# A change to a kernel

A Trainium2 kernel in Tile. Each change is traced through the code before it is run; then its result is given, and at the end why.

## The inputs

From the reference program:

~~~python
D_MODEL = 1024
BATCH = 1
SEQ = 256
DEPTH = 2
GRID_W = 64
CTX_LEN = 256
N_MIXERS = 3
RMS_EPS = 1e-6
ADA_CHUNKS = 6
D_RNN = D_MODEL
RG_BLOCK_W = 256
RG_BLOCKS = D_RNN // RG_BLOCK_W
CONV_WIDTH = 4
CONV_PAD = (2, 1)
LRU_C = 8.0
NA_HEAD_DIM = 64
NA_HEADS = D_MODEL // NA_HEAD_DIM
NA_ROWS_MAX = 8
NA_COLS = 16
FT_GROUPS = 4
FT_GROUP_W = D_MODEL // FT_GROUPS
D_FF = 7 * D_MODEL // 2
N_EXPERTS = 8
TOP_K = 2
kernel_name = "hybrid_rglru_natten_fnet_moe_dit"
_drawn_inputs = setup_inputs
def setup_inputs(seed: int = 0) -> dict:
    key = jax.random.key(seed)
    ks = jax.random.split(key, 32)
    (n_a, n_b, n_c), n_dense, n_moe = _layer_counts(DEPTH)
    d = D_MODEL
    def nrm(k, shape, s):
        return jax.random.normal(k, shape, jnp.float32) * s
    u = jax.random.uniform(ks[11], (n_a, 2, D_RNN), jnp.float32, 0.9, 0.999)
    a0 = u ** (1.0 / LRU_C)
    rg_lambda = jnp.log(a0) - jnp.log1p(-a0)
    return {
        "x": nrm(ks[0], (BATCH, SEQ, d), 1.0),
        "c": nrm(ks[1], (BATCH, d), 1.0),
        "ctx": nrm(ks[2], (BATCH, CTX_LEN, d), 1.0),
        "c_ctx": nrm(ks[3], (d,), 1.0),
        "ada_w": nrm(ks[4], (DEPTH, d, ADA_CHUNKS * d), 0.5 * d ** -0.5),
        "ada_b": nrm(ks[5], (DEPTH, ADA_CHUNKS * d), 0.02),
        "norm_g": 1.0 + nrm(ks[6], (DEPTH, 2, d), 0.1),
        "rg_w_in": nrm(ks[7], (n_a, d, 2 * D_RNN), d ** -0.5),
        "rg_conv_w": nrm(ks[8], (n_a, CONV_WIDTH, D_RNN), CONV_WIDTH ** -0.5),
        "rg_conv_b": nrm(ks[9], (n_a, D_RNN), 0.02),
        "rg_wa": nrm(ks[10], (n_a, 2, RG_BLOCKS, RG_BLOCK_W, RG_BLOCK_W), RG_BLOCK_W ** -0.5),
        "rg_ba": nrm(ks[12], (n_a, 2, D_RNN), 0.02),
        "rg_wi": nrm(ks[13], (n_a, 2, RG_BLOCKS, RG_BLOCK_W, RG_BLOCK_W), RG_BLOCK_W ** -0.5),
        "rg_bi": nrm(ks[14], (n_a, 2, D_RNN), 0.02),
        "rg_lambda": rg_lambda,
        "rg_w_out": nrm(ks[15], (n_a, D_RNN, d), D_RNN ** -0.5),
        "na_w_qkv": nrm(ks[16], (n_b, d, 3 * d), d ** -0.5),
        "na_q_g": 1.0 + nrm(ks[17], (n_b, NA_HEAD_DIM), 0.1),
        "na_k_g": 1.0 + nrm(ks[18], (n_b, NA_HEAD_DIM), 0.1),
        "na_rpb": nrm(ks[19], (n_b, NA_HEADS, 2 * NA_ROWS_MAX - 1, 2 * NA_COLS - 1), 0.1),
        "na_w_o": nrm(ks[20], (n_b, d, d), d ** -0.5),
        "ft_w_out": nrm(ks[21], (n_c, d, d), d ** -0.5),
        "ffn_w_gu": nrm(ks[22], (n_dense, d, 2 * D_FF), d ** -0.5),
        "ffn_w_down": nrm(ks[23], (n_dense, D_FF, d), D_FF ** -0.5),
        "moe_router": nrm(ks[24], (n_moe, d, N_EXPERTS), d ** -0.5),
        "moe_w_gu": nrm(ks[25], (n_moe, N_EXPERTS, d, 2 * D_FF), d ** -0.5),
        "moe_w_down": nrm(ks[26], (n_moe, N_EXPERTS, D_FF, d), D_FF ** -0.5),
    }
def setup_inputs(seed=0):
    import zlib
    import numpy as np
    out = dict(_drawn_inputs(seed))
    spreads = {}
    factors = {'rg_ba': 8.0, 'rg_bi': 8.0, 'na_q_g': 8.0, 'na_k_g': 8.0, 'na_rpb': 28.758}
    for name, (base, spread) in spreads.items():
        noise = np.random.default_rng([zlib.crc32(name.encode()), seed]).standard_normal(out[name].shape)
        drawn = base * np.exp(spread * noise) if base else spread * noise
        out[name] = jnp.asarray(drawn.astype(out[name].dtype))
    for name, factor in factors.items():
        out[name] = (out[name] * factor).astype(out[name].dtype)
    return out
~~~

## The kernel

This version passes the check below. Parts that the changes do not touch are left out, as marked.

~~~python
from contextlib import ExitStack
from functools import partial
import numpy as np
import concourse.bass as bass
import concourse.tile as tile
from concourse import bacc as _bacc
from concourse import mybir
from concourse.bass import ds
from concourse.bass_utils import run_bass_kernel_spmd
F32 = mybir.dt.float32
F32R = mybir.dt.float32r
I32 = mybir.dt.int32
AF = mybir.ActivationFunctionType
OP = mybir.AluOpType
AX = mybir.AxisListType
PSUM = bass.MemoryType.PSUM
P = 128
D = 1024
KT = D // P
T = 256
NT = 2 * T
FF = 3584
FT = FF // P
NE = 8
HEADS = 16
# ... lines 26 to 46 stand in the diff
            self.q.dma_start(r[:, :width], src)
            self.t[self.dma] = [r, None, None, pool]
            self.dma += 1
    def _split(self, n):
        self._dma()
        while self.spl < min(n, self.dma):
# ... lines 53 to 71 stand in the diff
        self.raw += self.whole
        self.whole = []
        self._split(i + self.split)
        assert self.spl > i
# ... lines 76 to 81 stand in the diff
        return r[:, :w]
def build(tc, a, out):
    nc = tc.nc
    with tc.tile_pool(name="k", bufs=1) as kp, tc.tile_pool(name="raw", bufs=4) as rawp, \
            tc.tile_pool(name="hi", bufs=2) as hip, tc.tile_pool(name="lo", bufs=2) as lop, \
            tc.tile_pool(name="sm", bufs=4) as sp, tc.tile_pool(name="xp", bufs=8) as xp, tc.tile_pool(name="ps", bufs=8, space=PSUM) as pp, ExitStack() as stack:
        up = stack.enter_context(tc.tile_pool(name="u", bufs=NU))
        def X(name, dt=F32):
            t = xp.tile([P, 512], dt, name=name, tag="x")
            return t
        def U(name, dt=F32):
            nonlocal up
            t = up.tile([P, 512], dt, name=name, tag="u")
            return t
        def PS(name):
            t = pp.tile([P, 512], F32, name=name, tag="p")
            return t
        def small(name, shape, dt=F32):
            t = sp.tile(shape, dt, name=name)
            return t
        act, tt, stt, ts = nc.scalar.activation, nc.vector.tensor_tensor, nc.vector.scalar_tensor_tensor, nc.vector.tensor_scalar
        mm = nc.tensor.matmul
        def mm3(ps, wl, wr, first, last):
            (lh, ll), (rh, rl) = wl, wr
            mm(ps, lhsT=lh, rhs=rh, start=first, stop=False)
# ... lines 107 to 113 stand in the diff
        cst = kp.tile([P, 4, P], F32, name="cst")
        ones, ident, tri, iota = (cst[:, i] for i in range(4))
        cT = kp.tile([P, KT, 2], F32, name="cT")
        cz = kp.tile([P, KT, 32], F32, name="cz")
        mod = kp.tile([P, 2, 6, KT, 2], F32, name="mod")
        A = kp.tile([P, 4, KT, 2], F32, name="A")
        rt = kp.tile([P, KT, NE], F32, name="rt")
        zp = [kp.tile([P, 2, T + 4], F32, name=f"zp{i}", tag=f"s{i}") for i in range(2)]
        qz = [kp.tile([P, 2, T], F32R, name=f"qz{i}", tag=f"s{i + 2}") for i in range(2)]
        def col(i, n=1):
            return cols[:, i:i + n]
# ... lines 125 to 144 stand in the diff
        for q in range(4):
            for i in range(7):
                order.append(("up", 7 * q + i))
                if i == 0 and q:
                    order.append(("down", q - 1))
        order.append(("down", 3))
        left = list(range(24))
# ... lines 152 to 160 stand in the diff
                for j in range(4):
# ... lines 162 to 168 stand in the diff
            add("wv", a["w_v"][i])
        for i in range(4):
            add("wo", a["w_o"][i])
# ... lines 172 to 175 left out
                if e or c:
                    for i in range(2):
                        add("mdown", a["m_down"][e if c else e - 1, 2 * ((c - 1) % 7) + i])
# ... lines 179 to 184 stand in the diff
            nc.sync.dma_start(t, a["xT"][:, k])
            x.append(t)
# ... lines 187 to 202 stand in the diff
                acc = small("acc", [P, 1])
                scr = U("scr")
                nc.vector.tensor_tensor_reduce(scr, raw[:, :512], scb[:, v, :512], 1.0, adab[:, l, c, f:f + 1],
                                               op0=OP.mult, op1=OP.add, accum_out=acc)
                scr = U("scr")
                nc.vector.tensor_tensor_reduce(scr, raw[:, 512:], scb[:, v, 512:], 1.0, acc,
                                               op0=OP.mult, op1=OP.add, accum_out=mod[:, l, c, f, v:v + 1])
        def set_A(n, f0, f1, vs=slice(0, 2)):
            l, i = divmod(n, 2)
            nv = vs.stop - vs.start
            g = cols[:, C_G + n * KT + f0:C_G + n * KT + f1].unsqueeze(2).to_broadcast([P, f1 - f0, nv])
            stt(A[:, n, f0:f1, vs], mod[:, l, 3 * i + 1, f0:f1, vs], 1.0, g, op0=OP.add, op1=OP.mult)
# ... lines 215 to 368 stand in the diff
                nc.gpsimd.tensor_tensor(i, i, z[f], op=OP.mult)
                t = U("th")
                c = d * KT + f
                act(t, e, AF.Tanh, scale=c4[:, c:c + 1])
                act(e, e, AF.Exp, scale=cm8[:, c:c + 1])
# ... lines 374 to 384 stand in the diff
                else:
# ... lines 386 to 407 stand in the diff
            ps = ada_ps[g]
            for k in range(4 * (n % 2), 4 * (n % 2) + 4):
                raw = W.get("ada0c")
                for j in range(4):
                    mm(ps[32 * j:32 * j + 32, :], lhsT=cz[:, k], rhs=raw[:, 512 * j:512 * j + 512], start=k == 0, stop=k == KT - 1,
                       tile_position=(0, 32 * j), skip_group_check=True)
            if n % 2 == 0:
                return
            s = U("adas")
            act(s, ps, AF.Copy)
            pm = PS("pm")
            for i in range(4):
                mm(pm[:, 8 * i:8 * i + 8], lhsT=s[:, P * i:P * i + P], rhs=col(C_SEL8, 8), start=True, stop=True)
            pv = pm[:, :32].rearrange("p (i c h v) -> p c h i v", i=4, c=2, h=2)
            for c in range(2):
# ... lines 423 to 478 stand in the diff
                ps = PS("po")
                for k in range(KT):
                    o = k * 256 + m * P
# ... lines 482 to 503 stand in the diff
                    w2 = W.get("up")
                    pg, pu = PS("pg"), PS("pu")
                    for ps, o in ((pg, 0), (pu, P)):
                        for k in range(KT):
                            mm3(ps, [w[:, k * 256 + o:k * 256 + o + P] for w in w2], hs[k], k == 0, k == KT - 1)
# ... lines 509 to 516 left out
                if ada_left and i >= 1:
                    raw = W.get("ada1")
# ... lines 519 to 521 left out
                    if c == 1 and f == 6:
                        set_A(2, 0, KT)
                    if c == 4 and f == 6:
                        set_A(3, 0, KT, slice(1, 2))
            else:
                if i == 3:
# ... lines 528 to 533 stand in the diff
                        ps = PS("pd")
                        for k in range(7):
                            o = k * 256 + m * P
                            mm3(ps, [w[:, o:o + P] for w in w2], hf[7 * i + k], k == 0, k == 6)
# ... lines 538 to 564 stand in the diff
                ps = PS("pk")
                for k in range(KT):
                    o = k * 256 + m * P
                    mm3(ps, [w[:, o:o + P] for w in w2], hs[k], k == 0, k == KT - 1)
                pk.append(ps)
        kraw, qraw, sqs = [], [], []
        pss = PS("ssk")
        for f in range(KT):
            t = X("kraw")
            act(t, pk[f], AF.Copy)
            sq = U("sq")
# ... lines 576 to 580 left out
        act(s, pss, AF.Sqrt, scale=1.0 / 64, bias=col(C_EPS))
        nc.vector.reciprocal(rk, s)
        psq = PS("ssq")
        for j in range(4):
            w2 = W.get("wq")
# ... lines 586 to 601 left out
        ts(qg8, col(C_QG), 0.125, None, op0=OP.mult)
# ... lines 603 to 611 left out
        ks, biases, scores, probs, pts, vs, os_ = {}, {}, {}, {}, {}, [[None] * 2 for _ in range(4)], {}
# ... lines 613 to 657 left out
        def turned(h):
            pr = probs.pop(h)
            pts[h] = []
            for j in range(2):
                ps = PS("ptt")
                for kk in range(2):
                    for qt in range(2):
                        o = kk * T + qt * P
                        nc.tensor.transpose(ps[:, o:o + P], pr[qt][0][:, (2 * j + kk) * P:(2 * j + kk + 1) * P], ident)
                pts[h].append(ps)
# ... lines 668 to 728 left out
        up = stack.enter_context(tc.tile_pool(name="m", bufs=NM))
        W.raw += [stack.enter_context(tc.tile_pool(name="raw2", bufs=NR))] * NR
        W.hi += [stack.enter_context(tc.tile_pool(name="hi2", bufs=2))] * 2
        W.lo += [stack.enter_context(tc.tile_pool(name="lo2", bufs=2))] * 2
        W.split, W.third = 4, 7
# ... lines 734 to 744 left out
        nrm = Norm(3, (1,))
        pl = [PS("pl") for _ in range(2)]
        def project(d, w2):
            ps = PS("po")
            for k in range(KT):
                o = k * 256 + (d % 2) * P
                mm3(ps[:, :T], [w[:, o:o + P] for w in w2], (os_[k][:, :T], os_[k][:, T:]), k == 0, k == KT - 1)
# ... lines 752 to 758 stand in the diff
            for q in range(2):
                mm(pl[q][:, :NE], lhsT=t[:, q * P:(q + 1) * P], rhs=rt[:, d], start=d == 0, stop=d == KT - 1)
                nc.tensor.transpose(ps[:, q * P:(q + 1) * P], t[:, q * P:(q + 1) * P], ident)
            for q in range(2):
                act(ht[q][d // 4][:, (d % 4) * P:(d % 4 + 1) * P], ps[:, q * P:(q + 1) * P], AF.Copy)
        rs = kp.tile([P, 4], F32, name="rs")
        xa = {}
        for d in range(KT):
            if d % 2 == 0:
                W.split = 4 if d < 6 else 3
                w2 = W.get("wo")
# ... lines 770 to 774 left out
        W.split = 4
# ... lines 776 to 781 left out
        gates = kp.tile([P, 2, NE], F32, name="gates")
# ... lines 783 to 786 left out
        wk = U("wk")[:, :2 * NE * NE].rearrange("p (q e o) -> p q e o", q=2, e=NE)
# ... lines 788 to 790 left out
        tt(wk2, lo_, le, op=OP.is_equal)
        tt(wk, lo_, le, op=OP.is_gt)
        tt(wk2, wk2, a_lt(cols, NE).unsqueeze(1).to_broadcast([P, 2, NE, NE]), op=OP.mult)
        tt(wk, wk, wk2, op=OP.add)
        nc.vector.tensor_reduce(rank, wk, axis=AX.X, op=OP.add)
        rank = rank.rearrange("p q e -> p (q e)")
        ts(sel, rank, 2.0, None, op0=OP.is_lt)
        ps = PS("pp")
# ... lines 799 to 802 left out
        ts(posf, rank, 2.0, BIG, op0=OP.is_ge, op1=OP.mult)
# ... lines 804 to 878 left out
        def down_chunk(weights, turned, py, c, back=None, y=None, between=None):
# ... lines 880 to 900 left out
        def gated(p, back, y):
            hi = U("yhi", F32R)
            lo = U("ylo", F32R)
            act(hi, p, AF.Copy, scale=back[1])
            stt(lo, p, back[1], hi.bitcast(F32), op0=OP.mult, op1=OP.subtract)
            y.append((hi, lo))
# ... lines 907 to 1027 left out
def add_expert(add, up, down, e):
# ... lines 1029 to 1032 left out
    for c in range(7):
        if c < 6:
            for i in range(4):
                add("mup", src(up, 4 * (c + 1) + i))
        for i in range(2):
            add("mdown", src(down, 2 * c + i))
# ... lines 1039 to 1045 stand in the diff
}
def _rows(w):
    k, n = w.shape
    return w.reshape(k // P, P, n).transpose(1, 0, 2)
def _pairs(w, step=256):
# ... lines 1051 to 1055 left out
def _kloc(rpb):
# ... lines 1057 to 1062 left out
    ri = np.where(inside, r[None] - r[:, None] + rmax - 1, 0)
# ... lines 1064 to 1066 left out
def _layout(x, c, ctx, c_ctx, ada_w, ada_b, norm_g, rg_w_in, rg_conv_w, rg_conv_b, rg_wa, rg_ba, rg_wi, rg_bi, rg_lambda,
            rg_w_out, na_w_qkv, na_q_g, na_k_g, na_rpb, na_w_o, ffn_w_gu, ffn_w_down, moe_router, moe_w_gu, moe_w_down):
    f = np.float32
    o = {}
    o["xT"] = np.concatenate([ctx[0], x[0]], 0).reshape(NT, KT, P).transpose(2, 1, 0)
# ... lines 1072 to 1087 stand in the diff
    o["router"] = _rows(moe_router[0])
    head = 2 * np.arange(KT)[None, :, None] + (np.arange(P) // 64)[:, None, None]
    sel = (head == np.arange(P)[None, None]).astype(f)
    o["selS"] = sel.reshape(P, 2, 512)
# ... lines 1092 to 1098 stand in the diff
    o["w_xz"] = wi[:, :768].reshape(4, 2, P, 768).transpose(0, 2, 1, 3).reshape(4, P, 1536)
    o["w_xzb"] = _pairs(wi[:, 768:1024])[0]
    o["w_gz"] = _pairs(wi[:, 1024:])
    g = np.stack([rg_wa[0], rg_wi[0]], 1)
    o["w_gate"] = g.reshape(2, 2, 4, 2, P, 256).transpose(2, 4, 0, 1, 3, 5).reshape(4, P, 2048)
    o["w_out"] = _pairs(rg_w_out[0])
    up = ffn_w_gu[0].reshape(KT, P, 2, FT, P)
# ... lines 1106 to 1134 left out
~~~

## The check

Each version is built for the chip and then run in the instruction-level simulator with its race detector on. The run must end, and the outputs must be finite and agree with the reference within bounds. A version can fail by a data race, a semaphore race, a deadlock, NaN or inf, wrong values, a read of memory that it has not written, or a refusal by the build. The simulator fills memory that was never written with NaN and refuses most reads of bytes that still belong to an earlier tile. Tile gives a tile its slot at its first write; tiles of one tag take their slots in the order in which the code first writes them, while other ready work may be reordered; a deadlock over slots is found when the kernel is built. The race detector takes semaphore waits and drains, with what follows from them, as order. Queue order serves between TensorE's matmuls and transposes, except in the row-tile case below; on another engine it does not order a compute instruction's write after an earlier compute instruction's read, whatever the distance. It also counts as data races, when nothing orders them, two engines on one PSUM bank and 32-partition quadrant, reads included; two matmuls from different row tiles of one tiling mode into one bank and quadrant; and two Pool instructions in which different Q7 cores both read or both write the same 16 partitions, the cores being counted from each operand's start partition. A wait on an engine's compute instruction covers its earlier compute instructions. Most reads of SBUF or PSUM bytes last written under another tensor's name are refused, padding included.

## Change 1, to the kernel above

~~~diff
--- before.py
+++ after.py
@@ -26,21 +26,32 @@
 EPS = 1e-6
 BIG = 4096.0
 C_ADAB, C_G, C_CW, C_CB, C_BA, C_BI, C_LAM, C_QG, C_KG, C_EPS = 0, 96, 128, 160, 168, 184, 200, 216, 217, 218
-C_SEL4, C_SEL8 = 219, 223
+C_SEL2, C_SEL8 = 219, 223
 C_LT = 231
 NCOL = C_LT + 64
 GENERAL = True
 MANUAL = True
 STEPS = [('operands', 4), ('score', 3), ('maxima', 3), ('exps', 2), ('turned', 1), ('values', 0), ('values_split', -1),
          ('normed', 2), ('turned_split', 1), ('scaled', 2)]
+STOP = False
+SPLIT_MODE = 'poolhi'
+MAN = False
+MIXER = "decay0 in0 conv0 conv1 zsplit0 gz0 conv2 conv3 conv4 conv5 conv6 conv7 zsplit1 ada0 gate0 gelu0 gz1 ada1 coef0 gelu1 scan0 zsplit2 gate1 gated0 gz2 coef1 gelu2 scan1 zsplit3 gate2 gated1 ada2 coef2 scan2 gate3 gated2 gz3 coef3 scan3 gelu3 gated3 ada3"
 NU, NM, NR, LEAD = 51, 8, 7, 3
+class Cut:
+    def __init__(self, parts):
+        self.parts = parts
+    def __getitem__(self, at):
+        o = at[1].start or 0
+        return self.parts[o // 512][:, o % 512:at[1].stop - o // 512 * 512]
 class Weights:
     def __init__(self, nc, raw, hi, lo, plan, q, split):
         self.nc, self.raw, self.hi, self.lo, self.plan, self.q, self.split = nc, list(raw), hi, lo, plan, q, split
         self.i = self.dma = self.spl = 0
         self.t, self.whole, self.third = {}, [], 0
+        self.end = len(plan)
     def _dma(self):
-        while self.raw and self.dma < len(self.plan):
+        while self.raw and self.dma < self.end:
             key, src, width, split = self.plan[self.dma]
             pool = self.raw.pop(0)
             r = pool.tile([P, 2048], F32, name="raw", tag="raw")
@@ -53,19 +64,34 @@
             key, src, width, split = self.plan[self.spl]
             if split:
                 t = self.t[self.spl]
+                if split == "cut":
+                    t[1], t[2] = (Cut([self.part("w", F32R) for _ in range(4)]) for _ in range(2))
+                    for j in range(0, 2048, 512):
+                        s = slice(j, j + 512)
+                        self.nc.scalar.activation(t[1][:, s], t[0][:, s], AF.Copy)
+                        self.nc.vector.tensor_tensor(t[2][:, s], t[0][:, s], t[1][:, s].bitcast(F32), op=OP.subtract)
+                    self.raw.append(t[3])
+                    self.spl += 1
+                    self._dma()
+                    continue
                 k = self.spl % len(self.hi)
                 hi = self.hi[k].tile([P, 2048], F32R, name="whi", tag="whi")
                 lo = self.lo[k].tile([P, 2048], F32R, name="wlo", tag="wlo")
-                if split == "pool":
+                if split == "poolhi":
                     self.nc.gpsimd.tensor_scalar(hi[:, :width], t[0][:, :width], 1.0, 0.0, op0=OP.mult, op1=OP.add)
                 else:
                     self.nc.scalar.activation(hi[:, :width], t[0][:, :width], AF.Copy)
-                eng = self.nc.gpsimd if self.third and self.spl % self.third == 0 else self.nc.vector
+                eng = self.nc.gpsimd if split == "pool" or self.third and self.spl % self.third == 0 else self.nc.vector
                 eng.tensor_tensor(lo[:, :width], t[0][:, :width], hi[:, :width].bitcast(F32), op=OP.subtract)
                 t[1], t[2] = hi, lo
                 self.raw.append(t[3])
             self.spl += 1
             self._dma()
+    def split_next(self):
+        n = self.spl
+        while not self.plan[n][3]:
+            n += 1
+        self._split(n + 1)
     def get(self, key):
         i = self.i
         assert self.plan[i][0] == key, (self.plan[i][0], key)
@@ -76,6 +102,8 @@
         self.i += 1
         r, hi, lo, pool = self.t.pop(i)
         w = self.plan[i][2]
+        if self.plan[i][3] == "cut":
+            return hi, lo
         if self.plan[i][3]:
             return hi[:, :w], lo[:, :w]
         self.whole = [pool]
@@ -107,7 +135,7 @@
             mm(ps, lhsT=lh, rhs=rl, start=False, stop=False)
             mm(ps, lhsT=ll, rhs=rh, start=False, stop=last)
         def pool_copy(out, x):
-            nc.gpsimd.tensor_scalar(out, x, 1.0, 0.0, op0=OP.mult, op1=OP.add)
+            return nc.gpsimd.tensor_scalar(out, x, 1.0, 0.0, op0=OP.mult, op1=OP.add)
         def split_lo(lo, x, hi):
             tt(lo, x, hi.bitcast(F32), op=OP.subtract)
         cols = kp.tile([P, NCOL], F32, name="cols")
@@ -125,20 +153,17 @@
         plan = []
         def add(key, src, width=2048, split=True):
             plan.append((key, src, width, split))
-        for half in range(2):
-            for i in range(4):
-                add(f"ada{half}", a["ada0"][half, i], split=False)
-            for i in (2 * half, 2 * half + 1):
-                add("xz", a["w_xz"][i], 1536)
-        add("xz", a["w_xzb"])
-        mixer_order = [("gz", 0), ("ada", 0), ("gate", 0), ("gz", 1), ("ada", 1), ("gate", 1), ("gz", 2), ("gate", 2), ("ada", 2),
-                       ("gate", 3), ("gz", 3), ("ada", 3)]
-        for what, n in mixer_order:
-            if what == "ada":
+        for q in range(4):
+            add("xz", a["w_xz"][q], 1536)
+        for step in MIXER.split():
+            what, n = step[:-1], int(step[-1])
+            if what == "in":
+                add("xz", a["w_xzb"])
+            elif what == "ada":
                 for i in range(4):
                     add("ada0c", a["ada0c"][n // 2, 4 * (n % 2) + i], split=False)
-            else:
-                add(what, a["w_" + what][n], split="pool")
+            elif what in ("gate", "gz"):
+                add(what, a["w_" + what][n], split=SPLIT_MODE)
         for i in range(4):
             add("wout", a["w_out"][i])
         order = []
@@ -152,9 +177,9 @@
         for what, i in order:
             if what == "up":
                 if i != 1:
-                    add("up", a["w_up"][i])
+                    add("up", a["w_up"][i], split=i or "cut")
                 if i == 0:
-                    add("up", a["w_up"][1])
+                    add("up", a["w_up"][1], split="pool")
                 if left and i >= 1:
                     add("ada1", a["ada1"][left.pop(0)], split=False)
             else:
@@ -162,7 +187,7 @@
                     add("down", a["w_down"][i, j], 1792)
         assert not left
         for i in range(4):
-            add("wk", a["w_k"][i])
+            add("wk", a["w_k"][i], split=("cut", "pool", True, True)[i])
         for i in range(4):
             add("wq", a["w_q"][i])
         for i in range(4):
@@ -179,6 +204,9 @@
         for i in range(2):
             add("mdown", a["m_down"][NE - 1, 12 + i])
         W = Weights(nc, [rawp] * 4, [hip] * 2, [lop] * 2, plan, nc.sync, 2)
+        W.part = U
+        started = ExitStack()
+        started.enter_context(tc.manual_schedule())
         x = []
         for k in range(KT):
             t = X("x")
@@ -187,16 +215,19 @@
         nc.gpsimd.dma_start(cT, a["cT"])
         nc.gpsimd.dma_start(cols, a["cols"])
         nc.gpsimd.dma_start(cst, a["cst"])
-        scb = kp.tile([P, 2, D], F32, name="scb", tag="scb")
-        nc.gpsimd.dma_start(scb, bass.AP(tensor=a["c2"].tensor, offset=a["c2"].offset, ap=[[0, P], [D, 2], [1, D]]))
-        nc.gpsimd.dma_start(rt, a["router"])
+        adas = {}
+        for q in range(4):
+            W.end = q + 1
+            if q == 0:
+                W._dma()
+            for i in ((0, 1), (2,), (3,), ())[q]:
+                adas[i] = [U("ada") for _ in range(KT)]
+                for k in range(KT):
+                    nc.sync.dma_start(adas[i][k], a["ada0"][i, k])
+            W._dma()
+        W.end = len(plan)
         nc.vector.memset(cz, 0.0)
-        for z in zp:
-            nc.vector.memset(z, 0.0)
-        for i in range(2):
-            nc.vector.memset(qz[i].bitcast(F32), 0.0)
         act(cz[:, :, 0:2], cT, AF.Silu)
-        act(scb, scb, AF.Silu)
         adab = col(C_ADAB, 96).rearrange("p (l c f) -> p l c f", l=2, c=6)
         def ada_dve(raw, l, c, f, vs):
             for v in vs:
@@ -215,154 +246,234 @@
         class Norm:
             def __init__(self, n, vs=(0, 1)):
                 self.n, self.l, self.i, self.vs = n, n // 2, n % 2, vs
-                self.blocks = [b for v in vs for b in (2 * v, 2 * v + 1)]
-            def add(self, k, xk):
+                self.r = self.s = None
+                self.sum, self.h = {}, {}
+            def _cut(self, xk, vs):
+                if len(vs) == 2:
+                    return [(slice(0, NT), xk)]
+                v = vs[0]
+                return [(HALF[v], xk if xk.shape[-1] == T else xk[:, HALF[v]])]
+            def add(self, k, xk, vs=None):
+                vs = vs or self.vs
                 sq = U("sq")
-                if isinstance(xk, tuple):
-                    for v in self.vs:
-                        act(sq[:, v * T:(v + 1) * T], xk[v], AF.Square)
+                for h, xv in self._cut(xk, vs):
+                    act(sq[:, h], xv, AF.Square)
+                t = slice(vs[0] * T, (vs[-1] + 1) * T)
+                if k == 0:
+                    self.sum = sq
                 else:
-                    act(sq, xk, AF.Square)
-                self.sum = sq if k == 0 else self.sum
-                if k:
-                    t = slice(self.blocks[0] * P, (self.blocks[-1] + 1) * P)
                     tt(self.sum[:, t], self.sum[:, t], sq[:, t], op=OP.add)
-            def finish(self, s=None):
-                turn = s is None
-                if turn:
-                    s = small("std", [P, 4])
+            def finish(self, s=None, vs=None):
+                self.factors(s, vs)
+                if s is None:
+                    self.turned(vs)
+            def factors(self, s=None, vs=None):
+                vs = vs or self.vs
+                self.s = s = s if s is not None else self.s if self.s is not None else small("std", [P, 4])
                 ps = PS("ss")
-                for b in self.blocks:
-                    mm(ps[:, b:b + 1], lhsT=self.sum[:, b * P:(b + 1) * P], rhs=ones[:, 0:1], start=True, stop=True)
-                b = slice(self.blocks[0], self.blocks[-1] + 1)
+                b = slice(2 * vs[0], 2 * vs[-1] + 2)
+                for i in range(b.start, b.stop):
+                    mm(ps[:, i:i + 1], lhsT=self.sum[:, i * P:(i + 1) * P], rhs=ones[:, 0:1], start=True, stop=True)
                 act(s[:, b], ps[:, b], AF.Sqrt, scale=1.0 / D, bias=col(C_EPS))
                 nc.vector.reciprocal(s[:, b], s[:, b])
-                if not turn:
-                    return
-                self.r = PS("rstd")
-                for b in self.blocks:
-                    nc.tensor.transpose(self.r[:, b * P:(b + 1) * P], s[:, b:b + 1].to_broadcast([P, P]), ident)
-            def apply(self, k, xk):
-                xr = U("xr")
-                hi = U("hhi", F32R)
-                lo = U("hlo", F32R)
-                for v in self.vs:
-                    h = slice(v * T, (v + 1) * T)
+            def turned(self, vs=None):
+                vs = vs or self.vs
+                self.r = self.r if self.r is not None else PS("rstd")
+                for i in range(2 * vs[0], 2 * vs[-1] + 2):
+                    nc.tensor.transpose(self.r[:, i * P:(i + 1) * P], self.s[:, i:i + 1].to_broadcast([P, P]), ident)
+            def apply(self, k, xk, vs=None):
+                self.end(self.start(k, xk, vs))
+                return self.h[k]
+            def start(self, k, xk, vs=None):
+                if k not in self.h:
+                    self.h[k] = U("hhi", F32R), U("hlo", F32R)
+                hi, xr = self.h[k][0], U("xr")
+                vs = vs or self.vs
+                for v in vs:
+                    h = HALF[v]
                     xv = xk[v] if isinstance(xk, tuple) else xk[:, h]
-                    b = mod[:, self.l, 3 * self.i, k, v:v + 1]
                     stt(xr[:, h], xv, A[:, self.n, k, v:v + 1], self.r[:, h], op0=OP.mult, op1=OP.mult)
-                    act(hi[:, h], xr[:, h], AF.Identity, bias=b)
-                    stt(lo[:, h], xr[:, h], b, hi[:, h].bitcast(F32), op0=OP.add, op1=OP.subtract)
-                return hi, lo
+                    act(hi[:, h], xr[:, h], AF.Identity, bias=mod[:, self.l, 3 * self.i, k, v:v + 1])
+                return k, xr, vs
+            def end(self, started):
+                k, xr, vs = started
+                hi, lo = self.h[k]
+                for v in vs:
+                    h = HALF[v]
+                    stt(lo[:, h], xr[:, h], mod[:, self.l, 3 * self.i, k, v:v + 1], hi[:, h].bitcast(F32), op0=OP.add, op1=OP.subtract)
+        HALF = [slice(0, T), slice(T, NT)]
+        def boundary(w2, hk, nk, done, nrm, xs, key):
+            wn = []
+            def old(v, m, ks):
+                if ks[0] == 0:
+                    po[v, m] = PS("po")
+                for k in ks:
+                    o = k * 256 + m * P
+                    mm3(po[v, m][:, HALF[v]], [t[:, o:o + P] for t in w2], [t[:, HALF[v]] for t in hk[k]], k == 0, k == nk - 1)
+            def new(v, t, k):
+                for m in range(2):
+                    o = k * 256 + m * P
+                    mm3(pn[t][m][:, HALF[v]], [w[:, o:o + P] for w in wn[t]], [h[:, HALF[v]] for h in nrm.h[k]], k == 0, k == KT - 1)
+            po = {}
+            old(0, 0, range(nk))
+            old(0, 1, range(nk))
+            W._split(W.i + 2)
+            act(small("std", [P, 4])[:, 0:1], col(C_EPS), AF.Sqrt)
+            done(6, po.pop((0, 0)), 0)
+            done(7, po.pop((0, 1)), 0)
+            old(1, 0, range(nk))
+            nrm.factors(None, (0,))
+            old(1, 1, range(nk // 2))
+            nrm.turned((0,))
+            old(1, 1, range(nk // 2, nk))
+            W.split = 0
+            pn = [[PS("pn") for _ in range(2)] for _ in range(2)]
+            wn = [W.get(key), W.get(key)]
+            started = [nrm.start(k, xs[k], (0,)) for k in range(2)]
+            for v in range(2):
+                for k in range(KT):
+                    nrm.end(started.pop(0))
+                    for t in range(2):
+                        new(v, t, k)
+                    if k + 2 < KT:
+                        started.append(nrm.start(k + 2, xs[k + 2], (v,)))
+                    if v == 0:
+                        if k == 0:
+                            done(6, po.pop((1, 0)), 1)
+                        if k == 1:
+                            done(7, po.pop((1, 1)), 1)
+                        if k == 2:
+                            nrm.factors(None, (1,))
+                        if k == 4:
+                            nrm.turned((1,))
+                        if k >= 6:
+                            started.append(nrm.start(k - 6, xs[k - 6], (1,)))
+                    elif k == 3:
+                        W.split_next()
+            return pn
         LAT = slice(T, NT)
         nrm = Norm(0)
         for k in range(KT):
             nrm.add(k, x[k])
         nrm.finish()
-        def ada_first(key, f0):
+        behind = None
+        def ada_first(q):
             ps = PS("ada")
-            for i in range(4):
-                raw = W.get(key).rearrange("p (k c n) -> p k c n", k=2, c=2)
-                for kk in range(2):
-                    for c in range(2):
-                        j = 2 * c + kk
-                        mm(ps[32 * j:32 * j + 32, :], lhsT=cz[:, 2 * i + kk], rhs=raw[:, kk, c], start=i == 0, stop=i == 3,
-                           tile_position=(0, 32 * j), skip_group_check=True)
+            for k, w in enumerate(adas.pop(q)):
+                j = k % 4
+                mm(ps[32 * j:32 * j + 32, :], lhsT=cz[:, k], rhs=w, start=k < 4, stop=k > 3,
+                   tile_position=(0, 32 * j), skip_group_check=True)
+            nonlocal behind
             s = U("adas")
-            act(s, ps, AF.Copy)
+            behind = act(s, ps, AF.Copy)
+            return s
+        def ada_summed(q, s):
             pm = PS("pm")
             for f in range(4):
-                mm(pm[:, 4 * f:4 * f + 4], lhsT=s[:, P * f:P * f + P], rhs=col(C_SEL4, 4), start=True, stop=True)
-            pv = pm[:, :16].rearrange("p (f c v) -> p f c v", f=4, c=2)
-            for c in range(2):
-                tt(mod[:, 0, c, f0:f0 + 4], pv[:, :, c], adab[:, 0, c, f0:f0 + 4].unsqueeze(2).to_broadcast([P, 4, 2]), op=OP.add)
-            set_A(0, f0, f0 + 4)
-        h0 = {}
+                mm(pm[:, 2 * f:2 * f + 2], lhsT=s[:, P * f:P * f + P], rhs=col(C_SEL2, 2), start=True, stop=True)
+            m = mod[:, 0, 0:2, 2 * q:2 * q + 2]
+            tt(m, pm[:, :8].rearrange("p (c f v) -> p c f v", c=2, f=2),
+               adab[:, 0, 0:2, 2 * q:2 * q + 2].unsqueeze(3).to_broadcast([P, 2, 2, 2]), op=OP.add)
+            set_A(0, 2 * q, 2 * q + 2)
+        h0 = nrm.h
+        W.split = 1
+        wz = W.get("xz")
+        ada_summed(0, ada_first(0))
         pz = [PS("pz") for _ in range(6)]
-        for half in range(2):
-            ada_first(f"ada{half}", 4 * half)
-            for k2 in (2 * half, 2 * half + 1):
+        for q in range(4):
+            k = 2 * q
+            nrm.apply(k, x[k])
+            nrm.apply(k + 1, x[k + 1])
+            for f in range(6):
+                mm3(pz[f], [w[:, f * P:f * P + P] for w in wz], h0[k], q == 0, False)
+            if q < 3:
+                s = ada_first(q + 1)
+            for f in range(6):
+                if f == 2 and q < 3:
+                    ada_summed(q + 1, s)
+                mm3(pz[f], [w[:, 768 + f * P:768 + f * P + P] for w in wz], h0[k + 1], False, q == 3)
+            if q < 3:
                 wz = W.get("xz")
-                for kk in range(2):
-                    k = 2 * k2 + kk
-                    h0[k] = nrm.apply(k, x[k])
-                    for f in range(6):
-                        o = kk * 768 + f * P
-                        mm3(pz[f], [w[:, o:o + P] for w in wz], h0[k], k == 0, k == KT - 1)
-        wz = W.get("xz")
-        for f in range(2):
-            t = PS("pz")
-            for k in range(KT):
-                o = k * 256 + f * P
-                mm3(t, [w[:, o:o + P] for w in wz], h0[k], k == 0, k == KT - 1)
-            pz.append(t)
+        W.split = 2
         del x
-        lam = col(C_LAM, 16)
+        for z in zp:
+            nc.vector.memset(z, 0.0)
+        for i in range(2):
+            nc.vector.memset(qz[i].bitcast(F32), 0.0)
         c4 = kp.tile([P, 16], F32, name="c4")
         cm8 = kp.tile([P, 16], F32, name="cm8")
-        y0 = small("sp0", [P, 16])
-        y1 = small("sp1", [P, 16])
-        y2 = small("sp2", [P, 16])
-        act(y0, lam, AF.Abs)
-        act(y0, y0, AF.Exp, scale=-1.0)
-        ts(y1, y0, 2.0, None, op0=OP.add)
-        nc.vector.reciprocal(y1, y1)
-        tt(y0, y0, y1, op=OP.mult)
-        tt(y1, y0, y0, op=OP.mult)
-        ts(y2, y1, 1.0 / 17, None, op0=OP.mult)
-        for n in (15, 13, 11, 9, 7, 5, 3):
-            stt(y2, y2, 1.0 / n, y1, op0=OP.add, op1=OP.mult)
-        stt(y2, y2, 1.0, y0, op0=OP.add, op1=OP.mult)
-        ts(y1, lam, -1.0, 0.0, op0=OP.mult, op1=OP.max)
-        stt(y2, y2, 2.0, y1, op0=OP.mult, op1=OP.add)
-        ts(c4, y2, 4.0, None, op0=OP.mult)
-        ts(cm8, y2, -8.0, None, op0=OP.mult)
-        z, zs, gl, ys = {}, {}, {}, {}
-        def conv(f):
+        z, zs, gl, ys, wg, ri, ada_ps = {}, {}, {}, {}, {}, {}, {}
+        pooled = None
+        DM = [(d, m) for d in range(2) for m in range(2)]
+        def do_in(_):
+            wz = W.get("xz")
+            for f in range(2):
+                t = PS("pz")
+                for k in range(KT):
+                    o = k * 256 + f * P
+                    mm3(t, [w[:, o:o + P] for w in wz], h0[k], k == 0, k == KT - 1)
+                pz.append(t)
+        def do_decay(_):
+            lam = col(C_LAM, 16)
+            y0, y1, y2 = (small(f"sp{i}", [P, 16]) for i in range(3))
+            with tc.issue_after(behind.ins):
+                act(y0, lam, AF.Abs)
+            act(y0, y0, AF.Exp, scale=-1.0)
+            ts(y1, y0, 2.0, None, op0=OP.add)
+            nc.vector.reciprocal(y1, y1)
+            tt(y0, y0, y1, op=OP.mult)
+            tt(y1, y0, y0, op=OP.mult)
+            ts(y2, y1, 1.0 / 17, None, op0=OP.mult)
+            for n in (15, 13, 11, 9, 7, 5, 3):
+                stt(y2, y2, 1.0 / n, y1, op0=OP.add, op1=OP.mult)
+            stt(y2, y2, 1.0, y0, op0=OP.add, op1=OP.mult)
+            ts(y1, lam, -1.0, 0.0, op0=OP.mult, op1=OP.max)
+            stt(y2, y2, 2.0, y1, op0=OP.mult, op1=OP.add)
+            ts(c4, y2, 4.0, None, op0=OP.mult)
+            ts(cm8, y2, -8.0, None, op0=OP.mult)
+        def do_conv(f):
             b = zp[f % 2]
             act(b[:, :, 2:T + 2], pz[f].rearrange("p (s t) -> p s t", s=2), AF.Copy)
+            pz[f] = None
             t = X("z")
             tv = t.rearrange("p (s t) -> p s t", s=2)
-            ts(tv, b[:, :, 0:T], col(C_CW + f), col(C_CB + f), op0=OP.mult, op1=OP.add)
+            act(tv, b[:, :, 0:T], AF.Identity, bias=col(C_CB + f), scale=col(C_CW + f))
             for j in range(1, 4):
                 stt(tv, b[:, :, j:j + T], col(C_CW + j * KT + f), tv, op0=OP.mult, op1=OP.add)
             z[f] = t
-        def zsplit(n):
+        def do_zsplit(n):
             for f in (2 * n, 2 * n + 1):
                 hi = U("zhi", F32R)
                 lo = U("zlo", F32R)
                 pool_copy(hi, z[f])
                 split_lo(lo, z[f], hi)
                 zs[f] = hi, lo
-        def gz(n):
+        def do_gz(n):
             wz = W.get("gz")
             for m in range(2):
                 ps = PS("pgz")
                 for k in range(KT):
                     o = k * 256 + m * P
                     mm3(ps, [w[:, o:o + P] for w in wz], h0[k], k == 0, k == KT - 1)
+                gl[2 * n + m] = ps
+        def do_gelu(n):
+            for f in (2 * n, 2 * n + 1):
                 t = U("gl")
-                gl[2 * n + m] = ps, t
-        def gelu(n):
-            for m in range(2):
-                ps, t = gl[2 * n + m]
-                act(t, ps, AF.Gelu_apprx_tanh)
-                gl[2 * n + m] = t
-        ri, th = {}, {}
-        DM = [(d, m) for d in range(2) for m in range(2)]
-        def gates(n, part):
-            if part == 0:
-                wg[n] = [w.rearrange("p (d g k m) -> p d g k m", d=2, g=2, k=2) for w in W.get("gate")]
-            for d, m in DM[:3] if part == 0 else DM[3:]:
+                act(t, gl[f], AF.Gelu_apprx_tanh)
+                gl[f] = t
+        def do_gate(n):
+            wg = [w.rearrange("p (d g k m) -> p d g k m", d=2, g=2, k=2) for w in W.get("gate")]
+            for d, m in DM:
                 f = 2 * n + m
                 for g in range(2):
                     ps = PS("pg")
                     for k in range(2):
-                        mm3(ps, [w[:, d, g, k, m * P:(m + 1) * P] for w in wg[n]], zs[2 * n + k], k == 0, k == 1)
+                        mm3(ps, [w[:, d, g, k, m * P:(m + 1) * P] for w in wg], zs[2 * n + k], k == 0, k == 1)
                     t = U("ri")
                     act(t, ps, AF.Sigmoid, bias=col((C_BI if g else C_BA) + d * KT + f))
                     ri[n, d, m, g] = t
-        def coefs(n):
+            del zs[2 * n], zs[2 * n + 1]
+        def do_coef(n):
             for d, m in DM:
                 f = 2 * n + m
                 e, i = ri[n, d, m, 0], ri[n, d, m, 1]
@@ -374,11 +485,13 @@
                 stt(t, e, 1.0, t, op0=OP.add, op1=OP.mult)
                 stt(e, t, 2.0, t, op0=OP.subtract, op1=OP.mult)
                 nc.gpsimd.tensor_scalar(t, t, -1.0, 1.0, op0=OP.mult, op1=OP.add)
-                th[n, d, m] = t
-        def scans(n):
+                ri[n, d, m, 2] = t
+        def do_scan(n):
             for d, m in DM:
-                e, i, t = ri[n, d, m, 0], ri[n, d, m, 1], th.pop((n, d, m))
+                e = ri[n, d, m, 0]
                 act(e, e, AF.Sqrt, scale=-1.0)
+            for d, m in DM:
+                e, i, t = (ri[n, d, m, j] for j in range(3))
                 tt(i, i, e, op=OP.mult)
                 if d == 0:
                     nc.vector.tensor_tensor_scan(e, t, i, 0.0, op0=OP.mult, op1=OP.add)
@@ -386,22 +499,21 @@
                     a0, a1 = slice(T - 1, None, -1), slice(NT - 1, T - 1, -1)
                     nc.vector.tensor_tensor_scan(e[:, a0], t[:, a0], i[:, a0], 0.0, op0=OP.mult, op1=OP.add)
                     nc.vector.tensor_tensor_scan(e[:, a1], t[:, a1], i[:, a1], e[:, 0:1], op0=OP.mult, op1=OP.add)
-        def gated(n):
+                del ri[n, d, m, 1], ri[n, d, m, 2]
+        def do_gated(n):
+            nonlocal pooled
             for m in range(2):
                 f = 2 * n + m
-                y = ri[n, 0, m, 0]
-                tt(y, y, ri[n, 1, m, 0], op=OP.add)
+                y = ri.pop((n, 0, m, 0))
+                tt(y, y, ri.pop((n, 1, m, 0)), op=OP.add)
                 tt(y, y, gl.pop(f), op=OP.mult)
                 hi = U("yhi", F32R)
                 lo = U("ylo", F32R)
-                pool_copy(hi, y)
+                pooled = pool_copy(hi, y)
                 split_lo(lo, y, hi)
                 ys[f] = hi, lo
-                del z[f], zs[f]
-            for key in [k for k in ri if k[0] == n]:
-                del ri[key]
-        ada_ps = {}
-        def ada_rest(n):
+                del z[f]
+        def do_ada(n):
             g = n // 2
             if n % 2 == 0:
                 ada_ps[g] = PS("ada")
@@ -423,56 +535,36 @@
                 for h in range(2):
                     tt(mod[:, 0, 2 + 2 * g + c, 4 * h:4 * h + 4], pv[:, c, h],
                        adab[:, 0, 2 + 2 * g + c, 4 * h:4 * h + 4].unsqueeze(2).to_broadcast([P, 4, 2]), op=OP.add)
-        wg = {}
-        conv(0)
-        conv(1)
-        zsplit(0)
-        gz(0)
-        for f in range(2, KT):
-            conv(f)
-        del pz
-        zsplit(1)
-        ada_rest(0)
-        gates(0, 0)
-        gates(0, 1)
-        gelu(0)
-        for n in range(4):
-            if n < 2:
-                gz(n + 1)
-            if n == 0:
-                ada_rest(1)
-            if n == 2:
-                ada_rest(2)
-            if n == 3:
-                gz(3)
-            coefs(n)
-            if n < 2:
-                gelu(n + 1)
-            scans(n)
-            if n < 2:
-                zsplit(n + 2)
-            if n < 3:
-                gates(n + 1, 0)
-            else:
-                gelu(3)
-            gated(n)
-            if n < 3:
-                gates(n + 1, 1)
-            else:
-                ada_rest(3)
+        if not MAN:
+            started.close()
+        mixer = {"in": do_in, "decay": do_decay, "conv": do_conv, "zsplit": do_zsplit, "gz": do_gz, "gelu": do_gelu, "gate": do_gate,
+                 "coef": do_coef, "scan": do_scan, "gated": do_gated, "ada": do_ada}
+        for step in MIXER.split():
+            mixer[step[:-1]](int(step[-1]))
+        started.close()
         set_A(1, 0, KT)
-        del h0, z, zs, gl, ri, th, wg
-        def residual(xk, ps, l, c, k):
-            for v in range(2):
+        del h0, z, zs, gl, ri, wg, pz
+        if STOP:
+            return
+        def residual(xk, ps, l, c, k, vs=(0, 1)):
+            for v in vs:
                 h = slice(v * T, (v + 1) * T)
                 stt(xk[:, h], ps[:, h], mod[:, l, c, k, v:v + 1], xk[:, h], op0=OP.mult, op1=OP.add)
         x = []
-        for k in range(KT):
-            t = X("x")
-            nc.gpsimd.dma_start(t, a["xT"][:, k])
-            x.append(t)
+        with tc.issue_after(pooled.ins):
+            for k in range(KT):
+                t = X("x")
+                nc.gpsimd.dma_start(t, a["xT"][:, k])
+                x.append(t)
+        scb = kp.tile([P, 2, D], F32, name="scb", tag="scb")
+        with tc.issue_after(pooled.ins):
+            nc.gpsimd.dma_start(scb, bass.AP(tensor=a["c2"].tensor, offset=a["c2"].offset, ap=[[0, P], [D, 2], [1, D]]))
+            nc.gpsimd.dma_start(rt, a["router"])
+        turning = ExitStack()
+        turning.enter_context(tc.manual_schedule())
         nrm = Norm(1)
-        for j in range(4):
+        for j in range(3):
+            W.split = 3 if j == 2 else 2
             wo = W.get("wout")
             for m in range(2):
                 d = 2 * j + m
@@ -482,22 +574,25 @@
                     mm3(ps, [w[:, o:o + P] for w in wo], ys[k], k == 0, k == KT - 1)
                 residual(x[d], ps, 0, 2, d)
                 nrm.add(d, x[d])
+        def wout_done(d, ps, v):
+            residual(x[d], ps, 0, 2, d, (v,))
+            nrm.add(d, x[d], (v,))
+        W.split = 1
+        pp2 = boundary(W.get("wout"), ys, KT, wout_done, nrm, x, "up")
+        hs = [nrm.h[k] for k in range(KT)]
+        turning.close()
+        W.split = 2
         del ys
-        nrm.finish()
-        hs, hf = [], {}
+        hf = {}
+        act(scb, scb, AF.Silu)
         ada_left = [(c, f) for c in range(6) for f in range(0, KT, 2)]
         xl = None
+        def down_done(d, ps, v):
+            h = HALF[v]
+            stt(xl[:, d] if v else x[d][:, h], ps[:, h], mod[:, 0, 5, d, v:v + 1], x[d][:, h], op0=OP.mult, op1=OP.add)
+            nrm.add(d, xl[:, d] if v else x[d][:, h], (v,))
         for what, i in order:
             if what == "up":
-                if i == 0:
-                    wt = [W.get("up"), W.get("up")]
-                    pp2 = [(PS("pg"), PS("pu")) for _ in range(2)]
-                    for k in range(KT):
-                        hs.append(nrm.apply(k, x[k]))
-                        for w2, pgu in zip(wt, pp2):
-                            for g in range(2):
-                                o = k * 256 + g * P
-                                mm3(pgu[g], [w[:, o:o + P] for w in w2], hs[k], k == 0, k == KT - 1)
                 if i < 2:
                     pg, pu = pp2[i]
                 else:
@@ -528,6 +623,9 @@
                     nrm = Norm(2)
                     xl = kp.tile([P, KT, T], F32, name="xl", tag="scb")
                 for j in range(4):
+                    if i == 3 and j == 3:
+                        break
+                    W.split = 3 if i == 3 and j == 2 else 2
                     w2 = W.get("down")
                     for m in range(2):
                         d = 2 * j + m
@@ -538,27 +636,26 @@
                         if i < 3:
                             residual(x[d], ps, 0, 5, d)
                         else:
-                            m5 = mod[:, 0, 5, d]
-                            stt(x[d][:, :T], ps[:, :T], m5[:, 0:1], x[d][:, :T], op0=OP.mult, op1=OP.add)
-                            stt(xl[:, d], ps[:, T:], m5[:, 1:2], x[d][:, T:], op0=OP.mult, op1=OP.add)
-                            nrm.add(d, (x[d][:, :T], xl[:, d]))
-                for k in range(7):
-                    del hf[7 * i + k]
+                            for v in range(2):
+                                down_done(d, ps, v)
+                if i < 3:
+                    for k in range(7):
+                        del hf[7 * i + k]
         del hs
-        nrm.finish()
+        turning = ExitStack()
+        turning.enter_context(tc.manual_schedule())
+        W.split = 1
+        pk = boundary(W.get("down"), [hf[21 + k] for k in range(7)], 7, down_done, nrm,
+                      [(x[k][:, :T], xl[:, k]) for k in range(KT)], "wk")
+        pk = pk[0] + pk[1]
+        hs = [nrm.h[k] for k in range(KT)]
+        turning.close()
+        W.split = 2
+        del x, hf
         selS, selB = [U("selS") for _ in range(2)], [U("selB") for _ in range(2)]
         for i in range(2):
             nc.gpsimd.dma_start(selS[i], a["selS"][:, i])
             nc.gpsimd.dma_start(selB[i], a["selB"][:, i])
-        hs, pk = [], []
-        wt = [W.get("wk"), W.get("wk")]
-        pk = [PS("pk") for _ in range(4)]
-        for k in range(KT):
-            hs.append(nrm.apply(k, (x[k][:, :T], xl[:, k])))
-            for j in range(4):
-                o = k * 256 + (j % 2) * P
-                mm3(pk[j], [w[:, o:o + P] for w in wt[j // 2]], hs[k], k == 0, k == KT - 1)
-        del x
         for j in (2, 3):
             w2 = W.get("wk")
             for m in range(2):
@@ -752,7 +849,7 @@
             stt(xl[:, d], ps[:, :T], mod[:, 1, 2, d, 1:2], xl[:, d], op0=OP.mult, op1=OP.add)
             t = U("xa")
             ts(t[:, :T], xl[:, d], A[:, 3, d, 1:2], None, op0=OP.mult)
-            nrm.add(d, (None, xl[:, d]))
+            nrm.add(d, xl[:, d])
             return t
         def turn_tokens(d, t):
             ps = PS("pht")
@@ -1039,7 +1136,7 @@
 SHAPES = {
     "xT": (P, KT, NT), "cT": (P, KT, 2), "c2": (2, D), "cols": (P, NCOL), "cst": (P, 4, P), "router": (P, KT, NE),
     "selS": (P, 2, 512), "selB": (P, 2, 512), "bias": (HEADS, P, 2 * T),
-    "ada0": (2, 4, P, 2048), "ada0c": (2, 8, P, 2048), "ada1": (24, P, 2048),
+    "ada0": (4, KT, P, 512), "ada0c": (2, 8, P, 2048), "ada1": (24, P, 2048),
     "w_xz": (4, P, 1536), "w_xzb": (P, 2048), "w_gate": (4, P, 2048), "w_gz": (4, P, 2048), "w_out": (4, P, 2048),
     "w_up": (FT, P, 2048), "w_down": (4, 4, P, 1792), "w_k": (4, P, 2048), "w_q": (4, P, 2048), "w_v": (4, P, 2048),
     "w_o": (4, P, 2048), "m_up": (NE, 28, P, 2048), "m_down": (NE, 14, P, 2048),
@@ -1072,16 +1169,16 @@
     c2 = np.stack([c_ctx, c[0]])
     o["c2"] = c2
     o["cT"] = c2.reshape(2, KT, P).transpose(2, 1, 0)
-    sel4, sel8 = np.zeros((P, 4), f), np.zeros((P, 8), f)
+    sel2, sel8 = np.zeros((P, 4), f), np.zeros((P, 8), f)
     for j in range(4):
         for v in range(2):
-            sel4[32 * j + v, 2 * (j // 2) + v] = 1
+            sel2[32 * j + v, v] = 1
             sel8[32 * j + v, 2 * j + v] = 1
     lt = np.tile(np.tril(np.ones((NE, NE), f), -1).reshape(1, -1), (P, 1))
     o["cols"] = np.concatenate([
         _cols(ada_b), _cols(norm_g.reshape(4, D)), _cols(rg_conv_w[0]), _cols(rg_conv_b), _cols(rg_ba[0]), _cols(rg_bi[0]),
         _cols(rg_lambda[0]), np.tile(na_q_g[0], 2)[:, None], np.tile(na_k_g[0], 2)[:, None], np.full((P, 1), EPS, f),
-        sel4, sel8, lt], 1)
+        sel2, sel8, lt], 1)
     i = np.arange(P)
     o["cst"] = np.stack([np.ones((P, P), f), np.eye(P, dtype=f), (i[:, None] < i[None]).astype(f),
                          np.tile(i.astype(f), (P, 1))], 1)
@@ -1092,7 +1189,7 @@
     o["selB"] = sel.transpose(2, 1, 0).reshape(P, 2, 512)
     o["bias"] = _kloc(na_rpb[0])
     w0 = ada_w[0].reshape(D, 6, D)
-    o["ada0"] = w0[:, :2].reshape(4, 2, P, 2, 2, 512).transpose(4, 0, 2, 1, 3, 5).reshape(2, 4, P, 2048)
+    o["ada0"] = w0[:, :2].reshape(KT, P, 2, 4, 256).transpose(3, 0, 1, 2, 4).reshape(4, KT, P, 512)
     o["ada0c"] = w0[:, 2:].reshape(KT, P, 2, 2048).transpose(2, 0, 1, 3)
     o["ada1"] = ada_w[1].reshape(D, 24, 2, P).transpose(1, 3, 2, 0).reshape(24, P, 2048)
     wi = rg_w_in[0]
~~~

### Trace

1. Hunks in order.
- Constants: `C_SEL4` becomes `C_SEL2` at the same offset 219; adds `MIXER`, `STOP = False`, `MAN = False`, class `Cut`.
- `Weights`: `self.end` limits DMA look-ahead; split `"cut"` puts hi and lo in 4+4 `U` tiles (tag `u`); `"poolhi"`, `"pool"`, `split_next`.
- `pool_copy` returns its instruction.
- Plan: ada0 leaves the plan; order follows `MIXER`; `up` 0 and `wk` 0 are cut, `up` 1 and `wk` 1 are pool.
- Start: `manual_schedule`, 32 `U("ada")` tiles by sync DMA; `scb` and `rt` loads and the `zp`/`qz` memsets move later.
- `Norm`: per-half operation; new `boundary` (PSUM tag `p`).
- `ada_first`/`ada_summed`: four quarters interleaved with `pz`.
- Mixer steps become `do_*` functions; first conv tap moves to ScalarE; all Sqrts precede the scans.
- Two `boundary` calls; `nrm.add(d, xl[:, d])`.
- Host: `ada0` is (4, 8, 128, 512); `sel2`.

2. Layout. `ada0[q,k]` holds columns (c=2, 256) for f tiles 2q and 2q+1. Tile k accumulates in quadrant `k % 4`, `start=k < 4`, two matmuls each. The Trainium skill, "PSUM — Partial Sum Buffer", says a first matmul clears bits per bank and written quadrant, so four groups in four quadrants are independent. `sel2` sums rows 32j+v into column v. Block f=0..3 is (c0,f0),(c0,f1),(c1,f0),(c1,f1), matching `"p (c f v)"`. `sel2` is still 4 wide, so `C_SEL8` = 223 holds. The stt in `set_A` and the `tt` each read at most one PSUM tensor.

3. Plan order. Gets: xz×4, `in0`, gz0, ada0, gate0, gz1, and so on; plan and execution parse the same `MIXER`. `split=i or "cut"` gives a truthy integer, which takes the default path. The down loop breaks at i=3, j=3 and `boundary` takes that weight. With `W.split = 0`, `_split(i)` covers indices below i only, so `assert self.spl > i` relies on `W._split(W.i + 2)`. That call is bounded by `self.dma`; each split returns a raw slot and calls `_dma`, so both next weights get split.

4. `u` slots at the start (NU = 51). The 32 ada tiles are written first. `nrm.add` allocates 8 `sq`, of which one stays until `factors`. Tag order puts all 32 ada first: 32 + 1 sum + a rotating `sq` fits. adas[0] frees 8 tiles after `ada_first(0)`. Peak is about 24 + 4 (h) + `xr` + `adas`, later 16 h with fewer ada tiles, well below 51. `cz` is written by the memset and the Silu before `lhsT=cz[:, k]`.

5. PSUM at the start (8 slots). `ss` dies at its Sqrt. `rstd` lives until `apply(7)`. Trip q=0: rstd + 6 `pz` = 7; `ada_first(1)` takes the 8th, its Copy frees it, then `pm` takes it at f == 2. Does `pm` wait on something behind it? It needs only the ScalarE Copy, already issued. Trip q=3 has no ada. `do_in` needs two more: rstd is free, 6 + 2 = 8. `gz0` needs two, freed by `conv0` and `conv1`, whose Copies depend on `pz` and the `zp` memsets.

6. hi/lo slots at the start. `[hip] * 2` is one pool, bufs 2. With `W.split = 1` get(i) splits only i. After `W.split = 2`, `do_in` get(4) splits 4 and 5; index 4 reuses the slot of 2, index 5 that of 3, whose readers are the q=3 matmuls. No cycle.

7. Mixer PSUM. `ada0` opens `ada_ps[0]`, held until `ada1`. At `gate0`: ada + 2 `pgz` = 3, and `pg` rotates through Sigmoids. `gz1` then `ada1`: ada + 2 + `pm` = 4. `ada2`..`ada3` holds one beside `gz3`. `zs` 2n is made before `gate` n in every case (zsplit0/1 before gate0, zsplit2 before gate1, zsplit3 before gate2). `gl` n precedes `gated` n. `u` at gate1: h0 16, zs 8, ri of block 0 up to 12, gl 4, new ri 8 = 48; scans release `i` and `t`, leaving margin.

8. `boundary` PSUM. po(0,0) and po(0,1) are freed by `done(6..7, v=0)`. po(1,0), `ss`, po(1,1), `rstd` follow. The v=0 loop writes four `pn`: po(1,0) + po(1,1) + rstd + 4 = 7. `done` at k=0,1 frees two before `ss` for v=1. Maximum 7. For `wk` the later j=2,3 add four `pk` with `rstd` dead: 8.

9. Two groups in one `pn` bank. v=0 writes columns 0:256 for k=0..7, then v=1 starts at k=0 in columns 256:512. Matmuls run in program order; the v=1 `start` clears bits only after v=0 has ended, and data stays. `started` pops: v=0 starts k+2 up to 7, appends (0,v=1) at k=6 and (1,v=1) at k=7, after (7,v=0) was appended at k=5. The order is correct.

10. `rstd` bank. `turned((1,))` writes columns 256:512 at k=4 while VectorE reads columns 0:256 for `start(6)` and later `start(7)`. Same tile and bank; Tile serializes two engines on one bank within a tile. The transpose is fp32 and overwrites its own columns only. Reads of half 1 start at k=6, after the write.

11. Written bytes. `sq` for one half is read only on slice `t`. `self.sum` comes from k=0 with both halves: Norm(1) gets a full add. For Norm(2), `down_done(0, ps, 0)` sets `self.sum = sq` with only columns 0:256 written. `down_done(0, ps, 1)` calls `add` again with k == 0, allocates a new `sq`, writes only columns 256:512 and executes `self.sum = sq` again. The first tile is dropped.

12. Following it. d=1, v=0: `_cut` gives `HALF[0]`, `t = slice(0, 256)`, and `tt(self.sum[:, t], self.sum[:, t], sq[:, t], op=OP.add)` reads columns 0:256 of the second `sq`, which nothing wrote under that tile. The `u` slot has been reused many times by then, so these bytes belong to an earlier tile and the read is refused. This occurs on every schedule. The old `add` wrote both halves of a tuple into one `sq`, which is why it passed. The loop `for v in range(2): down_done(d, ps, v)` with `d = 2 * j + m` = 0 is printed, so nothing unseen intervenes.

13. Remaining places. Norm(3, (1,)) adds once per k with shape T, writing and reading half 1 only. `scb` is loaded and passed through Silu before `ada_dve`; `xl` shares its tag, as bufs 1, after the last ada1 read. `h[k]` halves are each written before `new(v, ...)` reads them. The dummy Sqrt reads `cols` only. First `boundary` `u`: ys 16 + cut 8 + h 16 + sum, sq, xr about 46. Second: hf 14 + 8 + 16 + few. hi slots: w2 and the pool-split weight, with `split_next` taking the slot of w2 after `old` ends. What `manual_schedule` does is not defined in the printed lines.

14. Weighing. No slot cycle or illegal operand was found in the printed lines. The certain fault is the read in step 12 of the unwritten half of `self.sum` in Norm(2). It precedes any NaN or wrong value downstream. The forecast is a refused read of stale memory.

Verdict before the run: it reads memory that it has not written, or goes out of bounds (chance of passing: 3 in 100).

### Result

The version read memory that it had not written, or went out of bounds.

~~~text
RuntimeError: Attempt to read data for sbuf tensor sq_4962 (id: 755) accessed memory that's potentially conflicting with
  - flo_4202 (line 122, 
~~~

## Trying a fix

Step 12 found this fault: `sq_4962` is the second `sq` of Norm(2), and `flo_4202`, to which the cut message's "line 122" belongs, likely held the slot before. Both halves at `k == 0` must share one tile, as `factors` reads only `self.sum`.

~~~diff
--- before.py
+++ after.py
@@ -256,5 +256,5 @@
             def add(self, k, xk, vs=None):
                 vs = vs or self.vs
-                sq = U("sq")
+                sq = U("sq") if k or vs[0] == self.vs[0] else self.sum
                 for h, xv in self._cut(xk, vs):
                     act(sq[:, h], xv, AF.Square)
~~~

In Norm(2) the second half of feature tile 0 now fills columns 256:512 of the tile whose columns 0:256 are already written, so later sums read only written bytes. Norm(0), Norm(1) and Norm(3, (1,)) behave as before. One `u` tile fewer is taken, and no engine changes. The failing version was built, which speaks against a slot deadlock. What remains is a race or wrong value behind the first fault, in the second `boundary` or the left-out lines. Chance of passing: 85 in 100.

The patched version passed the check.

The run confirms the cause: with both halves of `k == 0` in one `sq`, the refused read is gone and no second fault shows; that `flo_4202` held the slot before stays a guess, and the patched version was not run on a chip. The patch cures the fault and gives up no part of the change: later halves still take their own `sq`, and each statistic is still formed per half.

## Why change 1 failed

The rule comes from the check: most reads of SBUF or PSUM bytes last written under another tensor's name are refused, and the read by `tt` here is one of them.

The kernel before the change has `self.sum = sq if k == 0 else self.sum`, but there `add` received the tuple and wrote both halves into one `sq` in a single call.

The code settles that a chip would be harmed (not run): the context half of the sum would lack the d = 0 squares and add stale bytes instead.

The trace in hindsight. Steps 11 and 12 decided it, with the real cause. No other fault was named; the patched version settles, for the build and the simulator, that the slots suffice and that `manual_schedule` does no harm.

Step 4 holds on the order: the 32 ada DMAs are the first writes of tag `u`. Its "Peak is about 24 + 4 (h)" counts from `ada_first(0)` on; the earlier 32 + sum + `sq` is higher and still below 51. Step 7 holds: at gate1 `zs` 2 to 5 are 4 pairs, 8 tiles, and 48 is an upper bound; once `scan0` has released `i` and `t`, 4 `ri` of block 0 remain, giving 16 + 8 + 4 + 4 + 8 = 40.

Step 13 rested on left-out lines for the ada1 reads.

To carry over. When a whole-tile accumulation is split into per-half calls, trace the branch that initialises the accumulator through every call that takes it, and check that the tile finally kept has every column written that later trips read.
